# A change to a kernel

A Trainium2 kernel in raw Bass. Each change is traced through the code before it is run; then its result is given, and at the end why.

## The inputs

From the reference program:

~~~python
D_MODEL = 1024
BATCH = 1
SEQ = 256
DEPTH = 2
CHUNK = 64
Q_BLOCK = 128
N_MIXERS = 3
EPS = 1e-6
RET_HEADS = 4
RET_DK = D_MODEL
RET_DV = 2 * D_MODEL
RET_HK = RET_DK // RET_HEADS
RET_HV = RET_DV // RET_HEADS
RET_IN = 2 * RET_DK + 2 * RET_DV
ROPE_BASE = 10000.0
FOX_HEADS = 16
FOX_HD = 64
FOX_W = FOX_HEADS * FOX_HD
FOX_IN = 4 * FOX_W + FOX_HEADS
FOX_FORGET_BIAS = 2.0
GLA_HEADS = 4
GLA_DK = D_MODEL // 2
GLA_DV = D_MODEL
GLA_HK = GLA_DK // GLA_HEADS
GLA_HV = GLA_DV // GLA_HEADS
GLA_RANK = 16
GLA_TAU = 16.0
GLA_IN = 2 * GLA_DK + 2 * GLA_DV + GLA_RANK
MAX_POS_OFFSET = 100000
DEPTH_2 = 1
ATTN_WIDTH = D_MODEL // 2
ATTN_HEADS = 8
ATTN_HEAD_DIM = ATTN_WIDTH // ATTN_HEADS
DILATED_PAIRS = ((128, 1), (512, 4), (2048, 16))
ATTN_BLOCK = 128
ROPE_THETA = 10000.0
HGRN_WIDTH = D_MODEL - ATTN_WIDTH
HGRN_EXPAND = 128
HGRN_HEADS = HGRN_WIDTH // HGRN_EXPAND
HGRN_CHUNK = 16
MIX_WIDTH = ATTN_WIDTH + HGRN_WIDTH
NORM_EPS = 1e-6
_drawn_inputs = setup_inputs
def setup_inputs(seed=0):
    out = dict(first_inputs(seed))
    for name, value in second_inputs(seed + 1).items():
        if name != "x":
            out[name + "_2"] = value
    return out
def setup_inputs(seed=0):
    import zlib
    import numpy as np
    out = dict(_drawn_inputs(seed))
    spreads = {}
    factors = {'norm_g': 4.666,
     'fox_b_f': 3.889,
     'fox_q_gain': 8.0,
     'fox_k_gain': 8.0,
     'final_g': 4.754,
     'norm1_w_2': 4.29,
     'hgrn_norm_w_2': 6.869,
     'norm2_w_2': 4.286,
     'final_norm_w_2': 2.716}
    for name, (base, spread) in spreads.items():
        noise = np.random.default_rng([zlib.crc32(name.encode()), seed]).standard_normal(out[name].shape)
        drawn = base * np.exp(spread * noise) if base else spread * noise
        out[name] = __import__('jax').numpy.asarray(drawn.astype(out[name].dtype))
    for name, factor in factors.items():
        out[name] = (out[name] * factor).astype(out[name].dtype)
    return out
~~~

## The kernel

This version passes the check below. Parts that the changes do not touch are left out, as marked.

~~~python
from contextlib import ExitStack
import concourse.bass as bass
import numpy as np
from concourse import mybir
P = 128
D = 1024
S = 256
EPS = 1e-6
FF = 2816
NEG = -1.0e30
F32 = mybir.dt.float32
F32R = mybir.dt.float32r
# ... lines 13 to 21 left out
def constants():
    t = np.zeros((P, C_END), np.float32)
    i = np.arange(P)
    row, col = i[:, None], i[None, :]
# ... lines 26 to 51 left out
    for n in range(7):
        m = 1 << n
        t[:, C_LVL + 128 * (n + 1):C_LVL + 128 * (n + 2)] = (
            (row // (2 * m) == col // (2 * m)) & (row // m % 2 == 0) & (col // m % 2 == 1))
# ... lines 56 to 65 left out
    def wait_ge(self, sem, n):
        if n > self.passed.get(id(sem), 0):
            self.passed[id(sem)] = n
            self.eng.wait_ge(sem, n)
NR, NH, UW = 8, 3, 1024
def rows_of(W, c0, w, k0, nk):
    return W[k0 * P:(k0 + nk) * P, c0:c0 + w].rearrange("(k p) n -> p k n", p=P)
# ... lines 73 to 90 left out
    after = (-1, 0, 1, 2, 3, 6, 9, 13, 16, 18, 20, 23, 25, 27, 30, 32, 34, 35, 36, 38, 39, 40, 41, 42)
# ... lines 92 to 120 left out
SPLIT_ORDER = [0, 2, 1, 3, 4, 5, 6, 7, 8, 9, 10, 11]
SUMMED = [(0,), (1,), (2, 3), (4, 5), (6, 7)]
VECTOR_ROWS = [4, 4, 7, 7, 7]
def program(nc, x_in, c_in, pos_in, mod_w, mod_b, norm_g, ret_w_in, ret_w_out, fox_w_in, fox_b_f,
            fox_q_gain, fox_k_gain, fox_w_out, final_g, norm1_w, w_in2, lb_logits, hgrn_nw, w_out2,
            norm2_w, w_gate_up, w_down, final_nw, consts, out):
    with ExitStack() as ctx:
        def sb(name, shape, dt=F32):
            return ctx.enter_context(nc.sbuf_tensor(name, shape, dt))
        sig = Signals(lambda name: ctx.enter_context(nc.semaphore(name)))
# ... lines 131 to 133 left out
        ahi = sb("ahi", [P, 30, S], F32R)
        alo = sb("alo", [P, 30, S], F32R)
        x = sb("x", [P, 2, D])
        acc = sb("acc", [P, 3 * D])
        gate = sb("gate", [P, 2, D])
# ... lines 139 to 151 left out
        st = sb("st", [P, 80])
        arena = sb("arena", [P, 13888])
        rowc = sb("rowc", [8, P])
        n1f = sb("n1f", [P, 8])
# ... lines 156 to 166 left out
        T = [ctx.enter_context(nc.psum_tensor(f"T{i}", [P, 512], F32)) for i in range(4)]
        Z = G + T
# ... lines 169 to 171 left out
        def col(t, k):
            return t[:, k:k + 1]
        g_col = cols[:, 0:16].rearrange("p (a k) -> p a k", a=2)
        n1_col, n2_col, hn_col, lb_col = cols[:, 16:24], cols[:, 24:32], cols[:, 32:36], cols[:, 36:44]
# ... lines 176 to 183 left out
        def sums_of(k, a):
            return (G[a] if k == 0 else T[a] if k == 1 else T[2 + k % 2])[:, 256 + a:257 + a]
        stage0 = gate[:, 0, :].rearrange("p (z n) -> p z n", z=4)
        cs = gate[:, 1, 512:1024].rearrange("p (f m n) -> p f m n", f=2, m=2)
# ... lines 188 to 196 left out
        xn1 = acc[:, 0:2048].rearrange("p (m d) -> p m d", m=2)
# ... lines 198 to 208 left out
        f2 = arena[:, 4096:6144].rearrange("p (m d) -> p m d", m=2)
# ... lines 210 to 219 left out
        mix = xn1
        qA = gate[:, 1, :].rearrange("p (b n) -> p b n", b=4)
# ... lines 222 to 224 left out
        PTw = gate[:, 0, :].rearrange("p (r n) -> p r n", r=2)
# ... lines 226 to 244 left out
        bank_of = {}
# ... lines 246 to 253 left out
        def _(e):
# ... lines 255 to 258 left out
            ready = {}
            products_n = [0]
            def bank(name, sem, n, i=None):
                if i is None:
                    i = at[0] % 4
                    at[0] += 1
                if ring[i] is not None:
                    on_.wait_ge(*ring[i])
                ring[i] = (sem, n)
                bank_of[name] = i
                return T[i]
            def products(u, m, accs, a0, first, last):
# ... lines 271 to 274 left out
                for k in range(2):
                    kt = a0 + k
                    on_.wait_ge(*ready[kt, m])
                    ah, al = ahi[:, kt, m * P:(m + 1) * P], alo[:, kt, m * P:(m + 1) * P]
# ... lines 279 to 303 left out
            t = bank("c", sig["cact"], 1)
            e.transpose(t[:, 0:8], rowc[:, :], idf[0:8, 0:8]).then_inc(sig["c_turned"], 1)
            keep_warm(20)
            turns = [0]
# ... lines 308 to 320 stand in the diff
                transposes(T[2 + k % 2], [xn0[:, m, k * P:(k + 1) * P] for m in range(2)], "x0_turned")
            def own_rows(g, i, a):
                r0 = VECTOR_ROWS[g]
                for r in range(r0, 8):
# ... lines 325 to 333 left out
            def summed(k):
                for m in range(2):
                    ready[k, m] = (sig["x0"], k + 1)
# ... lines 337 to 354 left out
            def rows_unit(u, k, columns=(0, 1)):
                on_.wait_ge(sig["used"], item_of[u] + 1)
                on_.wait_ge(*ready[k, 0])
                j = u % NH
                for c in columns:
                    wh, wl = whi[:, j, c * 512:(c + 1) * 512], wlo[:, j, c * 512:(c + 1) * 512]
                    for m in range(2):
                        ah, al = ahi[:, k, m * P:(m + 1) * P], alo[:, k, m * P:(m + 1) * P]
# ... lines 363 to 369 left out
            def turn_rows():
                on_.wait_ge(sig["filled"], 1)
                on_.wait_ge(sig["rows_in"], 16 * 9)
                t = bank("rows", sig["rows_read"], 3)
# ... lines 374 to 398 left out
            def turn_qk(n):
                on_.wait_ge(sig["rope"], 4 * n + 4)
                t = bank(("qk", n), sig["qk"], n + 1)
                transposes(t, [qr[:, n % 2, i * P:(i + 1) * P] for i in range(4)], "qk_turned")
            def scores(h):
                on_.wait_ge(sig["qk"], 6 + 2 * (h // 2))
                t = bank(("scores", h), sig["ST"], h + 1)
# ... lines 406 to 423 left out
            def weigh(h):
                on_.wait_ge(sig["vh"], 2 * h + 2)
                on_.wait_ge(sig["ST"], h + 1)
                t = bank(("weigh", h, 0), sig["normed"], 2 * h + 1)
                e.matmul(t[:, :], ST[:, h, 0:128], vh[:, h % 2, 0, :], start=True, stop=True).then_inc(sig["weigh"], 1)
                t = bank(("weigh", h, 1), sig["normed"], 2 * h + 2)
# ... lines 430 to 432 left out
            def left(tiles, slot, sem, n, at_bank=None):
                on_.wait_ge(sig[sem], n)
                i = lefts[0] = lefts[0] + 1
                t = bank(("left", i), sig["left_lo"], i, at_bank)
                transposes(t, tiles, "left_turned")
                for k in range(2):
                    for m in range(2):
                        ready[slot + k, m] = (sig["left_lo"], i)
# ... lines 441 to 443 left out
            def after_ss(part):
                if part == 0:
                    on_.wait_ge(sig["used"], SS1 + 1)
                    bank("ss1", sig["mod1"], 2)
                t = T[bank_of["ss1"]]
# ... lines 449 to 452 left out
            def gate_rows(layer, item, sums):
                on_.wait_ge(sig["used"], item + 1)
                for n in range(2):
                    t = bank(("gate", layer, n), sig["gate"], 2 * layer + n + 1)
# ... lines 457 to 489 left out
            on_.wait_ge(sig["xn1"], 1)
            for k0 in (0, 4):
                x_turn(xn1, k0, 0)
            t = bank("warm", sig["warm"], 1)
# ... lines 494 to 496 left out
            for n, (k0, m) in zip((0, 1, 2, 3), ((0, 0), (4, 0), (0, 1), (4, 1))):
                x_ready(0, k0, m, n)
            def turn_heads(n):
                m = n % 2
                on_.wait_ge(sig["hd"], n + 1)
                t = bank(("heads", n), sig["heads"], n + 1)
                transposes(t, [hd[:, m, i * P:(i + 1) * P] for i in range(4)], "heads_turned")
            def cum_turn():
                on_.wait_ge(sig["cum_parts"], 6)
                on_.wait_ge(sig["masks"], 1)
                t = bank("cumT", sig["cumT"], 1)
# ... lines 508 to 510 left out
            def cumulate():
                on_.wait_ge(sig["log_f"], 2)
                on_.wait_ge(sig["small_in"], 64)
                t = bank("cum", sig["cum"], 1)
# ... lines 515 to 519 left out
            on_.wait_ge(sig["xn1"], 2)
            for k0 in (0, 4):
                x_turn(xn1, k0, 1)
# ... lines 523 to 530 left out
            t = bank("forget", sig["forget"], 1)
            nhi, nlo = ahi[:, 29, 0:P], ahi[:, 29, P:2 * P]
            for k in range(8):
                on_.wait_ge(*ready[k, 0])
                on_.wait_ge(*ready[k, 1])
                wh, wl = nhi[:, k * 16:(k + 1) * 16], nlo[:, k * 16:(k + 1) * 16]
                e.matmul(t[0:16, 0:S], wh, ahi[:, k, :], start=k == 0, stop=False)
                e.matmul(t[0:16, 0:S], wl, ahi[:, k, :], start=False, stop=False)
                d = e.matmul(t[0:16, 0:S], wh, alo[:, k, :], start=False, stop=k == 7)
            d.then_inc(sig["forget_pe"], 1)
            on_.wait_ge(sig["forget"], 1)
            t = bank("forget_t", sig["forget"], 2)
# ... lines 543 to 573 left out
            def logits(name, groups, g, q, k, off_mask, sums=False):
# ... lines 575 to 579 left out
                t = [bank((name, "logits", g + z), sig[f"{name}_exp"], g + z + 1, z) for z in range(2)]
                for z in range(2):
                    mask_first(t[z], m, off_mask)
                if sums:
                    for i in range(4):
                        for z in range(2):
                            r, h, j = slice(64 * z, 64 * z + 48), heads[z][i // (m + 1)], i % (m + 1)
                            e.matmul(t[z][:, i * P:(i + 1) * P], selb[r, h:h + 1].to_broadcast([48, P]), cumT[r, j * P:(j + 1) * P],
                                     start=False, stop=False)
                for a in range(n):
                    for z in range(2):
                        b, half = heads[z][a] // 2, slice(64 * z, 64 * z + 64)
# ... lines 592 to 594 left out
            def values(name, groups, g, PT, v):
                m, heads = groups[g]
                on_.wait_ge(sig[f"{name}_turned"], g + 1)
                t = bank((name, "values", g), sig[f"{name}_out"], 2 * g + 2, 3)
# ... lines 599 to 603 left out
            def flip(name, g, PB):
                on_.wait_ge(sig[f"{name}_exp"], g + 1)
                t = bank((name, "flip", g), sig[f"{name}_turned"], g + 1, 2)
# ... lines 607 to 629 left out
            for k in range(4):
# ... lines 631 to 634 left out
                elif k == 3:
                    gate_rows(1, GATE1, gate[:, 1, :])
# ... lines 637 to 679 left out
            for n, (k0, m) in zip((4, 5, 6, 7), ((0, 0), (0, 1), (4, 0), (4, 1))):
                x_ready(16, k0, m, n)
            def turn_four(name, n, src, sem, v):
                on_.wait_ge(sig[sem], v)
                t = bank((name, n), sig[name], n + 1)
                transposes(t, [src[:, i * P:(i + 1) * P] for i in range(4)], f"{name}_turned")
            def level(n):
# ... lines 687 to 690 left out
                if n == 8:
                    t = bank("level8", sig["far"], 1)
# ... lines 693 to 696 left out
                for m in range(2):
                    t = bank(("level", n, m), sig["near"], 2 * n + m + 1)
# ... lines 699 to 778 left out
                    left_mix(0, ("win_out", 8), 0)
            for m in range(2):
                freed(0, m, "sgb", m + 1)
            on_.wait_ge(sig["vb"], 2)
# ... lines 783 to 789 stand in the diff
                    if m == 0:
                        d = e.matmul(o, SH[:, 0, h, :], vv[:, 0, :], start=True, stop=True)
                    else:
                        e.matmul(o, SH[:, 1, h, :], vv[:, 0, :], start=True, stop=False)
                        d = e.matmul(o, SH[:, 2, h, :], vv[:, 1, :], start=False, stop=True)
                d.then_inc(sig["hg_values"], 1)
            for n in range(4):
# ... lines 797 to 801 left out
                elif n >= 2:
                    left_mix(2 * n, ("hg_norm", 7))
# ... lines 804 to 813 left out
            for n, (k0, m) in zip((8, 9, 10, 11), ((0, 0), (0, 1), (4, 0), (4, 1))):
                x_ready(22, k0, m, n)
# ... lines 816 to 853 left out
        def _(e):
# ... lines 855 to 864 left out
            def stt(o, a, s, b, op0, op1, name):
                e.scalar_tensor_tensor(out=o, in0=a, scalar=s, in1=b, op0=op0, op1=op1).then_inc(sig[name], 1)
# ... lines 867 to 870 left out
            def item():
# ... lines 872 to 875 left out
                if it[0] == "f":
                    on_.wait_ge(sig["narrow_hi"], 1)
                    tt(ahi[:, 29, P:2 * P], raw_tile(n), ahi[:, 29, 0:P].bitcast(F32), ALU.subtract, "used")
                    return
                if it[0] == "w":
                    j = unit_of[n] % NH
                    on_.wait_ge(sig["hi"], unit_of[n] + 1)
                    tt(wlo[:, j, :], raw_tile(n), whi[:, j, :].bitcast(F32), ALU.subtract, "used")
# ... lines 884 to 886 left out
                o = acc[:, c0:c0 + D] if kind != (1, True) else gate[:, 1, :]
# ... lines 888 to 891 left out
                stt(o, raw_tile(n), col(cact, k), o, ALU.mult, ALU.add, "used")
# ... lines 893 to 900 left out
            def mod_sums(g, r0, r1):
# ... lines 902 to 904 left out
                for r in range(r0, r1):
# ... lines 906 to 911 left out
                    if r == 0:
                        ts(o, a, col(cact, 0), None, ALU.mult, None, "mod_sum")
                    else:
                        stt(o, a, col(cact, r), o, ALU.mult, ALU.add, "macc" if last else "mod_sum")
# ... lines 916 to 920 left out
            def x0_low(k):
                on_.wait_ge(sig["h_hi"], k + 1)
                tt(alo[:, k, :], stage0[:, k % 4, :], ahi[:, k, :].bitcast(F32), ALU.subtract, "x0")
# ... lines 924 to 929 left out
            t = T[bank_of["rows"]]
# ... lines 931 to 938 left out
            tt(n1f[:, :], t[:, 70:78], n1_col, ALU.mult, "rows_read")
# ... lines 940 to 956 left out
            tt(lbs[:, 0, :], lb_col[:, 0:4], lb_col[:, 4:8], ALU.subtract, "rows_read")
            def x_split(n, slot, k0, m, stage):
                p = SPLIT_ORDER.index(n)
                ms = slice(m * P, m * P + P)
                for z in range(2):
                    on_.wait_ge(sig["x_act"], 2 * p + z + 1)
                    copy(ahi[:, slot + k0 + 2 * z:slot + k0 + 2 * z + 2, ms], stage[:, (2 * p + z) % 4, :, :], "x_split")
                for z in range(2):
# ... lines 965 to 970 stand in the diff
                on_.wait_ge(sig["sincos"], 2)
                on_.wait_ge(sig["rope"], 4 * n)
                A = rot[:, 0, :].rearrange("p (b n) -> p b n", n=P)
# ... lines 974 to 982 left out
                tt(o[:, :, 0, :], A4[:, :, 0, :], B4[:, :, 1, :], ALU.subtract, "rope")
                tt(o[:, :, 1, :], B4[:, :, 0, :], A4[:, :, 1, :], ALU.add, "rope")
            def angles(part):
                BIG, PI = 12582912.0, 3.1415925
                if part == 0:
# ... lines 988 to 996 left out
                    ts(tmp_k, tmp_k, BIG, None, ALU.subtract, None, "angle")
                elif part == 1:
                    for i, step in enumerate((6.28125, 1014 * 2.0 ** -19, 2 * np.pi - 6.28125 - 1014 * 2.0 ** -19)):
                        on_.wait_ge(sig["angle"], 4 + i)
                        stt(tmp_r, tmp_k, -step, tmp_r, ALU.mult, ALU.add, "angle")
                else:
# ... lines 1003 to 1005 left out
                    stt(tmp_k, tmp_r, np.pi / 2, tmp_k, ALU.add, ALU.add, "angle")
# ... lines 1007 to 1009 left out
            def scored(h):
                on_.wait_ge(sig["dec_in"], 16)
                on_.wait_ge(sig["scores"], h + 1)
                tt(ST[:, h, :], T[bank_of["scores", h]][:, 0:384], dec[:, h, :], ALU.mult, "ST")
# ... lines 1014 to 1026 left out
            def weighed(h):
                on_.wait_ge(sig["normed"], 2 * h)
                for m in range(2):
                    t = T[bank_of["weigh", h, m]]
# ... lines 1031 to 1039 left out
                for m in range(2):
# ... lines 1041 to 1044 left out
                    stt(st[:, 2 + m:3 + m], mv[:, 0:1], -1.0, mv[:, 1:2], ALU.mult, ALU.mult, "weigh_dve")
            lefts = [0]
            def left_low(slot):
                i = lefts[0] = lefts[0] + 1
                t2 = T[bank_of["left", i]][:, :].rearrange("p (k n) -> p k n", k=2)
                on_.wait_ge(sig["left_hi"], i)
                tt(alo[:, slot:slot + 2, :], t2, ahi[:, slot:slot + 2, :].bitcast(F32), ALU.subtract, "left_lo")
            def after_ss():
                on_.wait_ge(sig["cols1"], 1)
                t = T[bank_of["ss1"]]
                copy(AB[:, 1, 8:16], t[:, 0:8], "mod1")
                stt(AB[:, 1, 0:8], t[:, 8:16], 1.0, g_col[:, 1, :], ALU.add, ALU.mult, "mod1")
# ... lines 1057 to 1073 left out
            def add_gated(i, c, m, b, layer, res, same):
                cs_ = slice(512 * c, 512 * c + 512)
# ... lines 1076 to 1078 left out
                on_.wait_ge(sig["gate"], 2 * layer + 2)
                tt(y, G[2 * c + m][:, :], gate[:, layer, cs_], ALU.mult, f"res{b}")
                on_.wait_ge(sig[f"res{b}"], 2 * i + 1)
                tt(x[:, m, cs_], x[:, m, cs_], y, ALU.add, f"res{b}")
# ... lines 1083 to 1103 left out
            ts(xn1[:, 0, :], x[:, 0, :], col(st, 72), None, ALU.mult, None, "xn1")
# ... lines 1105 to 1107 left out
            x_split(0, 0, 0, 0, stage1)
# ... lines 1109 to 1111 left out
            ts(xn1[:, 1, :], x[:, 1, :], col(st, 73), None, ALU.mult, None, "xn1")
            ring_to(u + 1)
            x_split(2, 0, 0, 1, stage1)
            x_split(1, 0, 4, 0, stage1)
            x_split(3, 0, 4, 1, stage1)
# ... lines 1117 to 1124 left out
            def cum_parts():
# ... lines 1126 to 1129 left out
                ts(n, T[bank_of["cum"]][:, 0:32], -1.0, None, ALU.mult, None, "cum")
# ... lines 1131 to 1133 left out
                tt(by_m[0], by_m[3], part[0], ALU.subtract, "cum_parts")
# ... lines 1135 to 1137 left out
                tt(by_m[1], by_m[0], part[1], ALU.subtract, "cum_parts")
# ... lines 1139 to 1149 left out
            for c in range(4):
# ... lines 1151 to 1157 left out
                if c == 0:
                    on_.wait_ge(sig["forget_pe"], 1)
                    copy(zT, T[bank_of["forget"]][0:16, 0:S], "forget")
# ... lines 1161 to 1163 left out
                if c == 0:
                    on_.wait_ge(sig["forget_pe"], 2)
                    on_.wait_ge(sig["small_in"], 64)
                    tt(fz[:, 0, :].rearrange("p (m n) -> p m n", m=2), T[bank_of["forget_t"]][:, 0:32].rearrange("p (m n) -> p m n", m=2),
                       bc(bf[:, None, :], P, 2, 16), ALU.add, "forget")
                    on_.wait_ge(sig["forget"], 2)
                    stt(fz[:, 1, :], fz[:, 0, :], -1.0, fz[:, 0, :], ALU.mult, ALU.max, "log_f")
                    on_.wait_ge(sig["log_act"], 2)
                    stt(fz[:, 2, :], fz[:, 0, :], 0.0, fz[:, 1, :], ALU.min, ALU.subtract, "log_f")
            def attention(name, groups, PT, out_heads):
                windowed = name == "win"
                def logits(g):
                    n, r = len(groups[g][1]), g % 2
                    t = T[bank_of[name, "logits", g]]
# ... lines 1178 to 1180 left out
                def flip(g):
                    m = groups[g][0]
                    t, o = T[bank_of[name, "flip", g]], PT[:, g % 2, :]
# ... lines 1184 to 1193 left out
                def weighted(g):
                    m, heads = groups[g]
                    n, rs = len(heads), st[:, 52:56]
                    o4 = T[bank_of[name, "values", g]][:, 0:65 * n].rearrange("p (h n) -> p h n", h=n)
# ... lines 1198 to 1232 left out
            for n in range(4):
                ring_to(u + 2)
                u += 1
                if n == 0:
                    gated_fox(1)
# ... lines 1238 to 1251 stand in the diff
            u += 4
            def norm_f():
                v, r1, r2, w = (st[:, z:z + 2] for z in (72, 74, 76, 78))
                sx, sf = (st[:, z:z + 4].rearrange("p (m c) -> p m c", c=2) for z in (64, 68))
                on_.wait_ge(sig["sq1"], 4)
                on_.wait_ge(sig["sf1"], 4)
# ... lines 1258 to 1264 left out
                stt(r2, v, EPS, w, ALU.mult, ALU.add, "norm_f")
# ... lines 1266 to 1269 left out
            def put_h(m):
                on_.wait_ge(sig["norm_f"], 6)
                on_.wait_ge(sig["mix_in"], 32)
                on_.wait_ge(sig["x_turned"], 8)
                stt(x[:, m, :], x[:, m, :], col(st, 74 + m), fg, ALU.mult, ALU.mult, "h")
            def to_tok(name, b):
                for m in range(2):
# ... lines 1277 to 1279 left out
                    ts(tok[:, m, :], G[2 * b + m][:, :], col(st, 76 + m), None, ALU.mult, None, f"{name}_tok")
# ... lines 1281 to 1287 left out
            def level(n):
                if n == 8:
                    return
                for m in range(2):
                    t = T[bank_of["level", n, m]]
# ... lines 1293 to 1324 left out
            def rope_win(c, b):
                for m in range(2):
# ... lines 1327 to 1331 left out
                    stt(A, s, col(st, 76 + m), bc(csb[:, 0, m, None, :], P, 16, 32), ALU.mult, ALU.mult, "win_rope")
                    stt(B, s, col(st, 76 + m), bc(csb[:, 1, m, None, :], P, 16, 32), ALU.mult, ALU.mult, "win_rope")
# ... lines 1334 to 1337 left out
                    on_.wait_ge(sig["wqk_turned"], n - 1)
                    tt(o[:, :, 0, :], A4[:, :, 0, :], B4[:, :, 1, :], ALU.subtract, "win_rope")
                    tt(o[:, :, 1, :], B4[:, :, 0, :], A4[:, :, 1, :], ALU.add, "win_rope")
            for k in range(4):
# ... lines 1342 to 1349 stand in the diff
                on_.wait_ge(sig["res1"], 2 * k + 2)
                tt(f2[:, m, cs_], x[:, m, cs_], fg[:, cs_], ALU.mult, "f_prod")
            for k in range(4):
                ring_to(u + 2)
# ... lines 1354 to 1403 left out
            e.tensor_reduce(s8, TM[0].rearrange("p (h n) -> p h n", h=8), AX.X, ALU.add).then_inc(sig["hg_norm"], 1)
            on_.wait_ge(sig["hg_norm"], 1)
            root(s8, s8, P, "hg_norm", 0, "hg_norm_act", 1)
            on_.wait_ge(sig["hg_norm"], 3)
            for m in range(2):
                t = T[bank_of["hg_values", m]]
                tt(mix[:, m, 512:1024].rearrange("p (h n) -> p h n", h=4), t[:, :].rearrange("p (h n) -> p h n", h=4),
                   bc(s8[:, 4 * m:4 * m + 4, None], P, 4, P), ALU.mult, "hg_norm")
            def left_low_scaled(slot, k):
                i = lefts[0] = lefts[0] + 1
                t = T[bank_of["left", i]]
                on_.wait_ge(sig["left_hi"], i)
                for n in range(2):
                    d = e.scalar_tensor_tensor(out=alo[:, slot + n, :], in0=t[:, n * S:(n + 1) * S], scalar=col(hn_col, k + n),
                                               in1=ahi[:, slot + n, :].bitcast(F32), op0=ALU.mult, op1=ALU.subtract)
                d.then_inc(sig["left_lo"], 1)
            for n in range(4):
# ... lines 1421 to 1424 left out
                elif n == 1:
                    on_.wait_ge(sig["sgb"], 2)
                    for m in range(2):
                        on_.wait_ge(sig["hg_norm"], 4 + m)
                        tt(mix[:, m, 512:1024], mix[:, m, 512:1024], sgb[:, m, :], ALU.mult, "hg_norm")
                else:
                    left_low_scaled(2 * n, 2 * n - 4)
            def add_plain(c, m, b):
                cs_ = slice(512 * c, 512 * c + 512)
                on_.wait_ge(sig["g"], done_at[u_out[c], m])
                on_.wait_ge(sig["h"], 2)
                tt(x[:, m, cs_], G[2 * c + m][:, :], x[:, m, cs_], ALU.add, f"res{b}")
            u_out = {0: u + 1, 1: u + 3}
            ring_to(u + 2)
            ring_to(u + 3)
# ... lines 1440 to 1447 stand in the diff
            u += 4
            def hidden(c, w, ups, first):
                for m in range(2):
                    on_.wait_ge(sig["silu"], 2 * c + m + 1)
                    on_.wait_ge(sig["left_turned"], left_of_hid(c - 2))
                    stt(hid[:, c % 2, m, 0:w], ups[m][:, first:first + w], col(st, 72 + m), sgt[:, c % 2, m, 0:w],
# ... lines 1454 to 1456 left out
                return base + 2 * c + 2 if c >= 0 else 0
            for c in range(6):
                for k in range(4):
# ... lines 1460 to 1467 stand in the diff
                        on_.wait_ge(sig["sq2"], 4)
                        tt(r, sx[:, :, 0], sx[:, :, 1], ALU.add, "rms2")
                        on_.wait_ge(sig["rms2"], 1)
# ... lines 1471 to 1494 left out
            for m in range(2):
# ... lines 1496 to 1500 left out
                for c in range(2):
                    cs_ = slice(512 * c, 512 * c + 512)
                    stt(xn1[:, m, cs_], x[:, m, cs_], col(st, 72 + m), fn[:, cs_], ALU.mult, ALU.mult, "out")
        @block.scalar
        def _(e):
            on_ = Once(e)
            def act(o, a, f, name=None, scale=1.0, bias=0.0, accum=None):
                if accum is not None:
                    d = e.activation(o, a, f, scale=scale, bias=bias, accum_out=accum)
                elif f == ACT.Copy:
                    d = e.activation(o, a, f, scale=scale)
                else:
                    d = e.activation(o, a, f, scale=scale, bias=bias)
                if name:
                    d.then_inc(sig[name], 1)
            done = [0]
            def ring_to(u):
                while done[0] <= item_of[u]:
# ... lines 1519 to 1523 left out
                    if items[n][0] == "f":
                        act(ahi[:, 29, 0:P], raw_tile(n), ACT.Copy, "narrow_hi")
# ... lines 1526 to 1529 left out
                    act(whi[:, v % NH, :], raw_tile(n), ACT.Copy, "hi")
            def x_act(n, stage, k0, f, scale, shift=None):
                p = SPLIT_ORDER.index(n)
                t = T[bank_of["x", n]]
                on_.wait_ge(sig["x_turned"], n + 1)
                for z in range(2):
                    on_.wait_ge(sig["x_split"], 4 * (p - 2) + 3 + z)
                    for i in range(2):
# ... lines 1538 to 1543 stand in the diff
            lefts = [0]
            def left_high(slot):
                i = lefts[0] = lefts[0] + 1
                on_.wait_ge(sig["left_turned"], i)
                act(ahi[:, slot:slot + 2, :], T[bank_of["left", i]][:, :].rearrange("p (k n) -> p k n", k=2), ACT.Copy, "left_hi")
# ... lines 1549 to 1551 left out
            act(cact[:, :], T[bank_of["c"]][:, 0:8], ACT.Silu, "cact")
            for m in range(2):
                on_.wait_ge(sig[f"x_in{m}"], 16)
                act(xn0[:, m, :], x[:, m, :], ACT.Square, "sq", accum=st[:, m:m + 1])
            on_.wait_ge(sig["rms"], 1)
            act(st[:, 0:2], st[:, 0:2], ACT.Sqrt, "rms_act")
            def normal(k0):
                on_.wait_ge(sig["rms"], 2)
                for m in range(2):
                    act(xn0[:, m, k0 * P:(k0 + 4) * P], x[:, m, k0 * P:(k0 + 4) * P], ACT.Copy, "xn", scale=col(st, m))
            def x0_high(k):
# ... lines 1563 to 1565 left out
                act(stage0[:, k % 4, :], T[2 + k % 2][:, 0:256], ACT.Identity, "h_in", scale=col(AB[:, 0, :], k), bias=col(AB[:, 0, :], 8 + k))
                on_.wait_ge(sig["h_in"], k + 1)
                act(ahi[:, k, :], stage0[:, k % 4, :], ACT.Copy, "h_hi")
# ... lines 1569 to 1580 left out
            def mod_scale(layer):
                return lambda k: col(AB[:, layer, :], k)
            def mod_shift(layer):
                return lambda k: col(AB[:, layer, :], 8 + k)
            stage1 = acc[:, 2048:3072].rearrange("p (z n s) -> p z n s", z=4, n=2)
            def values_of(h, c, b):
                on_.wait_ge(sig["g"], c)
                on_.wait_ge(sig["weigh"], 2 * h - 2)
                for m in range(2):
                    act(vh[:, h % 2, m, :], G[2 * b + m][:, :], ACT.Copy, "vh")
# ... lines 1591 to 1598 left out
            gates_of(0, T[0:2])
            ring_to(14)
            e.dma_start(dec, consts[:, C_DEC:C_DEC + 1536].rearrange("p (h n) -> p h n", h=4)).then_inc(sig["dec_in"], 16)
            def turned_qk(n):
# ... lines 1603 to 1606 left out
                act(o[:, 4 * (c % 2):4 * (c % 2) + 4, m * P:(m + 1) * P], T[bank_of["qk", n]][:, :].rearrange("p (b n) -> p b n", b=4),
                    ACT.Copy, "qk")
            u = 12
            for c in range(4):
                for k in range(4):
# ... lines 1612 to 1615 left out
                    elif c == 0 and k == 2:
                        on_.wait_ge(sig["rows_read"], 4)
                        act(lbs[:, 1, :], lbs[:, 0, :], ACT.Sigmoid, "lb", scale=-1.0)
# ... lines 1619 to 1629 left out
            def normalise(h):
                for m in range(2):
                    on_.wait_ge(sig["weigh_dve"], 10 * h + 8 + 2 * m)
                    on_.wait_ge(sig["left_turned"], 2 * h - 2)
                    act(on[:, h % 2, m, :], T[bank_of["weigh", h, m]][:, :], ACT.Identity, "normed",
                        scale=st[:, 21 + 2 * m:22 + 2 * m], bias=st[:, 2 + m:3 + m])
# ... lines 1636 to 1653 left out
            def gate_copies(layer):
                for n in range(2):
                    on_.wait_ge(sig["gate_rows"], 2 * layer + n + 1)
                    act(gate[:, layer, 512 * n:512 * n + 512], T[bank_of["gate", layer, n]][:, :], ACT.Copy, "gate")
            def square(c, m, b, n):
                cs_ = slice(512 * c, 512 * c + 512)
                on_.wait_ge(sig[f"res{b}"], n)
                act(xn1[:, m, cs_], x[:, m, cs_], ACT.Square, f"sq{b}", accum=st[:, 64 + 2 * m + c:65 + 2 * m + c])
# ... lines 1662 to 1680 left out
            x_act(0, stage1, 0, ACT.Identity, mod_scale(1), mod_shift(1))
# ... lines 1682 to 1685 left out
            x_act(2, stage1, 0, ACT.Identity, mod_scale(1), mod_shift(1))
            x_act(1, stage1, 4, ACT.Identity, mod_scale(1), mod_shift(1))
            x_act(3, stage1, 4, ACT.Identity, mod_scale(1), mod_shift(1))
            def heads(n):
# ... lines 1690 to 1692 left out
                act((qF, kF)[c // 2][:, 4 * (c % 2):4 * (c % 2) + 4, m * P:(m + 1) * P],
                    T[bank_of["heads", n]][:, :].rearrange("p (b n) -> p b n", b=4), ACT.Copy, "heads", scale=gains[:, c // 2:c // 2 + 1])
            u += 2
            for c in range(4):
                for k in range(4):
# ... lines 1698 to 1701 left out
                    if c == 1 and k == 3:
# ... lines 1703 to 1705 left out
                        act(cumT[0:112, :], T[bank_of["cumT"]][0:112, 0:S], ACT.Copy, "cumT")
# ... lines 1707 to 1709 left out
                for m in range(2):
                    on_.wait_ge(sig["head_rms"], 4 * c + m - 3)
                    act(PBf[:, m, :], G[2 * (c % 2) + m][:, :], ACT.Square, "head_sq")
                on_.wait_ge(sig["head_rms"], 4 * c + 3)
                act(st[:, 24:40], st[:, 24:40], ACT.Sqrt, "head_act")
                if c == 0:
                    on_.wait_ge(sig["log_f"], 1)
                    act(fz[:, 1, :], fz[:, 1, :], ACT.Exp, "log_act", scale=-1.0)
                    on_.wait_ge(sig["log_act"], 1)
                    act(fz[:, 1, :], fz[:, 1, :], ACT.Ln, "log_act", bias=ones[:, 0:1])
            def weights_of(name, groups, PB, steps):
                for what, g in steps:
# ... lines 1722 to 1725 left out
                    t = T[bank_of[name, "logits", g]]
                    on_.wait_ge(sig[f"{name}_max"], g + 1)
                    on_.wait_ge(sig[f"{name}_flip"], g - 1)
                    for k in range(n):
                        act(PB[:, r, k * nk:(k + 1) * nk], t[:, k * nk:(k + 1) * nk], ACT.Exp,
                            f"{name}_exp" if k == n - 1 else None, bias=col(st, 44 + 4 * r + k))
# ... lines 1732 to 1740 left out
            def fox_va(c, b):
                on_.wait_ge(sig["g"], done_at[u - 1, 1])
                on_.wait_ge(sig["v_one"], 1)
                for m in range(2):
                    act(va[:, m, 8 * c:8 * c + 8, 0:64], G[2 * b + m][:, :].rearrange("p (h n) -> p h n", h=8), ACT.Copy, "va")
            def fox_silu(c, b):
                on_.wait_ge(sig["g"], done_at[u - 1, 1])
                on_.wait_ge(sig["x_split"], 16)
# ... lines 1749 to 1769 left out
            for n in range(4):
                ring_to(u + 2)
                u += 1
# ... lines 1773 to 1783 stand in the diff
                m = 1 << (n - 1)
                qn, qi = (n + 1) % 2, n % 2
                kn, ki = n % 2, (n - 1) % 2
# ... lines 1787 to 1791 left out
                act(q4[qn][:, :, 0, :], q4[qi][:, :, 0, :], ACT.Copy, "hg_act")
                act(k4[kn][:, :, 1, :], k4[ki][:, :, 1, :], ACT.Copy, "hg_act")
            def from_four(name, n, o, f, scale=1.0):
                on_.wait_ge(sig[f"{name}_turned"], n + 1)
                act(o, T[bank_of[name, n]][:, :].rearrange("p (h n) -> p h n", h=4), f, name, scale=scale)
# ... lines 1797 to 1806 stand in the diff
                    ring_to(u + 2)
                    u += 1
# ... lines 1809 to 1817 stand in the diff
                if k == 0:
                    on_.wait_ge(sig["norm_f"], 3)
                    act(st[:, 74:76], st[:, 72:74], ACT.Sqrt, "norm_f_act")
                    on_.wait_ge(sig["norm_f"], 5)
# ... lines 1822 to 1851 left out
            for m in range(2):
                act(vaw[:, m, :, 0:64], G[m][:, :].rearrange("p (h n) -> p h n", h=8), ACT.Copy, "vaw", scale=col(st, 76 + m))
            steps = attention_steps(len(WIN))
            for k in range(4):
                ring_to(u + 2)
                u += 1
                if k == 0:
                    on_.wait_ge(sig["level"], 17)
                    act(SH[:, 1, :, :], T[bank_of["level8"]][:, :].rearrange("p (h n) -> p h n", h=4), ACT.Copy, "far")
                weights_of("win", WIN, PBw, steps[k])
            on_.wait_ge(sig["g"], done_at[u - 1, 1])
            for m in range(2):
                act(vb[:, m, :], G[2 + m][:, :], ACT.Copy, "vb", scale=col(st, 76 + m))
# ... lines 1865 to 1872 left out
            for m in range(2):
                act(sgb[:, m, :], G[m][:, :], ACT.Silu, "sgb", scale=col(st, 76 + m))
            for m in range(2):
                on_.wait_ge(sig["hg_values"], m + 1)
                act(TM[0][:, 512 * m:512 * m + 512], T[bank_of["hg_values", m]][:, :], ACT.Square, "hg_sq")
            on_.wait_ge(sig["hg_norm"], 2)
            act(st[:, 56:64], st[:, 56:64], ACT.Sqrt, "hg_norm_act")
            def left_high_scaled(slot, k):
                i = lefts[0] = lefts[0] + 1
                t = T[bank_of["left", i]]
                on_.wait_ge(sig["left_turned"], i)
                for n in range(2):
                    act(ahi[:, slot + n, :], t[:, n * S:(n + 1) * S], ACT.Copy, "left_hi" if n else None, scale=col(hn_col, k + n))
            for n in range(4):
                ring_to(u + 2)
                u += 1
                if n == 0:
                    left_high(2)
                elif n >= 2:
# ... lines 1892 to 1899 stand in the diff
            on_.wait_ge(sig["h"], 2)
            e.dma_start(fn, final_nw.rearrange("(a n) -> a n", a=1).partition_broadcast(P).rearrange("p a n -> p (a n)")).then_inc(sig["fn_in"], 16)
            for c in range(6):
                for k in range(4):
# ... lines 1904 to 1911 stand in the diff
                            square(k, m, 2, 2 * k + m + 1)
                    if c == 0 and k == 2:
                        on_.wait_ge(sig["rms2"], 2)
                        act(st[:, 72:74], st[:, 72:74], ACT.Sqrt, "rms2_act")
# ... lines 1916 to 1921 left out
                for m in range(2):
                    act(sgt[:, c % 2, m, 0:w], G[m][:, 0:w], ACT.Silu, "silu", scale=col(st, 72 + m))
# ... lines 1924 to 1941 left out
            e.dma_start(out_v[:, 0, 512:1024], xn1[:, 0, 512:1024]).then_inc(sig["stored"], 16)
            root(1, 3, 5)
            on_.wait_ge(sig["out"], 4)
            e.dma_start(out_v[:, 1, 512:1024], xn1[:, 1, 512:1024]).then_inc(sig["stored"], 16)
        @block.gpsimd
        def _(e):
# ... lines 1948 to 1980 left out
            fill(gate[:, 1, :], 0.0, "acc_zero")
            on_.wait_ge(sig["acc_zero"], 2)
            e.dma_start(gate[0:1, 1, :], mod_b[1:2, 2 * D:3 * D]).then_inc(sig["acc_in"], 16)
# ... lines 1984 to 1994 left out
        def _(e):
# ... lines 1996 to 2016 left out
            e.dma_start(out_v[:, 0, 0:512], xn1[:, 0, 0:512]).then_inc(sig["stored"], 16)
            on_.wait_ge(sig["out"], 3)
            e.dma_start(out_v[:, 1, 0:512], xn1[:, 1, 0:512]).then_inc(sig["stored"], 16)
# ... lines 2020 to 2039 left out
~~~

## The check

Each version is built for the chip and then run in the instruction-level simulator with its race detector on. The run must end, and the outputs must be finite and agree with the reference within bounds. A version can fail by a data race, a semaphore race, a deadlock, NaN or inf, wrong values, a read of memory that it has not written, or a refusal by the build. The simulator fills memory that was never written with NaN and refuses most reads of bytes that still belong to an earlier tile.

## Change 1, to the kernel above

~~~diff
--- before.py
+++ after.py
@@ -308,13 +308,13 @@
             def x_turn(src, k0, m):
                 n = turns[0]
                 turns[0] += 1
-                t = bank(("x", n), sig["x_act"], 2 * SPLIT_ORDER.index(n) + 2)
+                p = SPLIT_ORDER.index(n)
+                t = bank(("x", n), *((sig["x_act"], 2 * p + 2) if n < 4 else (sig["x_split"], 4 * p + 4)))
                 transposes(t, [src[:, m, k * P:(k + 1) * P] for k in range(k0, k0 + 4)], "x_turned")
             def x_ready(slot, k0, m, n):
                 p = SPLIT_ORDER.index(n)
-                for z in range(2):
-                    for k in range(2):
-                        ready[slot + k0 + 2 * z + k, m] = (sig["x_split"], 4 * p + 3 + z)
+                for k in range(4):
+                    ready[slot + k0 + k, m] = (sig["x_split"], 4 * p + (3 + k // 2 if n < 4 else 1 + k))
             def turn_x0(k):
                 on_.wait_ge(sig["xn"], 2 if k < 4 else 4)
                 on_.wait_ge(sig["h_in"], k - 1)
@@ -783,7 +783,7 @@
             on_.wait_ge(sig["near"], 16)
             on_.wait_ge(sig["far"], 1)
             for m in range(2):
-                t = bank(("hg_values", m), sig["hg_norm"], 4 + m)
+                t = bank(("hg_values", m), sig["hg_norm"], 4 + m, 1 + m)
                 for h in range(4):
                     vv = vb[:, :, h * P:(h + 1) * P]
                     o = t[:, h * P:(h + 1) * P]
@@ -965,6 +965,13 @@
                     b = slot + k0 + 2 * z
                     on_.wait_ge(sig["x_split"], 4 * p + 1 + z)
                     tt(alo[:, b:b + 2, ms], stage[:, (2 * p + z) % 4, :, :], ahi[:, b:b + 2, ms].bitcast(F32), ALU.subtract, "x_split")
+            def x_low(n, slot, k0, m, scale):
+                p = SPLIT_ORDER.index(n)
+                t, ms = T[bank_of["x", n]], slice(m * P, m * P + P)
+                for k in range(4):
+                    on_.wait_ge(sig["x_act"], 2 * p + k // 2 + 1)
+                    b = slot + k0 + k
+                    stt(alo[:, b, ms], t[:, k * P:(k + 1) * P], scale(k0 + k), ahi[:, b, ms].bitcast(F32), ALU.mult, ALU.subtract, "x_split")
             stage1 = acc[:, 2048:3072].rearrange("p (z n s) -> p z n s", z=4, n=2)
             def rope(n, src):
                 m = n % 2
@@ -1238,14 +1245,13 @@
                 elif n < 3:
                     left_low(10 + 2 * n)
             u_out = {0: u + 1, 1: u + 3}
-            stage2 = gate[:, 0, :].rearrange("p (z n s) -> p z n s", z=4, n=2)
             ring_to(u + 2)
             ring_to(u + 3)
             add_gated(0, 0, 0, 1, 1, sgf, -1)
             add_gated(1, 0, 1, 1, 1, sgf, -1)
             ring_to(u + 4)
-            x_split(4, 16, 0, 0, stage2)
-            x_split(5, 16, 0, 1, stage2)
+            x_low(4, 16, 0, 0, lambda k: col(n1f, k))
+            x_low(5, 16, 0, 1, lambda k: col(n1f, k))
             ring_to(u + 5)
             add_gated(2, 1, 0, 1, 1, sgf, 0)
             add_gated(3, 1, 1, 1, 1, sgf, 1)
@@ -1342,8 +1348,8 @@
                 ring_to(u + 2)
                 u += 1
                 if k == 0:
-                    x_split(6, 16, 4, 0, stage2)
-                    x_split(7, 16, 4, 1, stage2)
+                    x_low(6, 16, 4, 0, lambda k: col(n1f, k))
+                    x_low(7, 16, 4, 1, lambda k: col(n1f, k))
                 c, m = k // 2, k % 2
                 cs_ = slice(512 * c, 512 * c + 512)
                 on_.wait_ge(sig["mix_in"], 32)
@@ -1440,8 +1446,8 @@
             add_plain(0, 0, 2)
             add_plain(0, 1, 2)
             ring_to(u + 4)
-            x_split(8, 22, 0, 0, stage2)
-            x_split(9, 22, 0, 1, stage2)
+            x_low(8, 22, 0, 0, lambda k: col(n2_col, k))
+            x_low(9, 22, 0, 1, lambda k: col(n2_col, k))
             ring_to(u + 5)
             add_plain(1, 0, 2)
             add_plain(1, 1, 2)
@@ -1460,8 +1466,8 @@
                     ring_to(u + 2)
                     u += 1
                     if c == 0 and k == 0:
-                        x_split(10, 22, 4, 0, stage2)
-                        x_split(11, 22, 4, 1, stage2)
+                        x_low(10, 22, 4, 0, lambda k: col(n2_col, k))
+                        x_low(11, 22, 4, 1, lambda k: col(n2_col, k))
                     if c == 0 and k == 2:
                         r = st[:, 72:74]
                         sx = st[:, 64:68].rearrange("p (m c) -> p m c", c=2)
@@ -1538,6 +1544,12 @@
                         k = 2 * z + i
                         act(stage[:, (2 * p + z) % 4, i, :], t[:, k * P:(k + 1) * P], f, "x_act" if i else None,
                             scale=scale(k0 + k), bias=shift(k0 + k) if shift else 0.0)
+            def x_high(n, slot, k0, m, scale):
+                p = SPLIT_ORDER.index(n)
+                t, ms = T[bank_of["x", n]], slice(m * P, m * P + P)
+                on_.wait_ge(sig["x_turned"], n + 1)
+                for k in range(4):
+                    act(ahi[:, slot + k0 + k, ms], t[:, k * P:(k + 1) * P], ACT.Copy, "x_act" if k % 2 else None, scale=scale(k0 + k))
             def sqrt_table():
                 on_.wait_ge(sig["filled"], 2)
                 act(spare[:, 0:1], ones[:, 0:1], ACT.Sqrt)
@@ -1773,11 +1785,10 @@
                 if n in (1, 2):
                     left_high(10 + 2 * n)
             sqrt_table()
-            stage2 = gate[:, 0, :].rearrange("p (z n s) -> p z n s", z=4, n=2)
             ring_to(u + 4)
             on_.wait_ge(sig["rows_read"], 3)
-            x_act(4, stage2, 0, ACT.Copy, lambda k: col(n1f, k))
-            x_act(5, stage2, 0, ACT.Copy, lambda k: col(n1f, k))
+            x_high(4, 16, 0, 0, lambda k: col(n1f, k))
+            x_high(5, 16, 0, 1, lambda k: col(n1f, k))
             ring_to(u + 5)
             u += 4
             def unchanged(n):
@@ -1797,10 +1808,16 @@
             def turned_win(n):
                 m = n % 2
                 from_four("wqk", n, (qA, kA)[n // 2][:, :, m * P:(m + 1) * P], ACT.Copy, (0.125, 1.0)[n // 2])
+            def square_f(k):
+                c, m = k // 2, k % 2
+                cs_ = slice(512 * c, 512 * c + 512)
+                on_.wait_ge(sig["f_prod"], k + 1)
+                on_.wait_ge(sig["sq1"], k + 1)
+                act(xn1[:, m, cs_], f2[:, m, cs_], ACT.Square, "sf1", accum=st[:, 68 + 2 * m + c:69 + 2 * m + c])
             ring_to(u + 2)
             u += 1
-            x_act(6, stage2, 4, ACT.Copy, lambda k: col(n1f, k))
-            x_act(7, stage2, 4, ACT.Copy, lambda k: col(n1f, k))
+            x_high(6, 16, 4, 0, lambda k: col(n1f, k))
+            x_high(7, 16, 4, 1, lambda k: col(n1f, k))
             on_.wait_ge(sig["left_turned"], 12)
             for k in range(4):
                 if k:
@@ -1809,9 +1826,9 @@
                 c, m = k // 2, k % 2
                 cs_ = slice(512 * c, 512 * c + 512)
                 square(c, m, 1, 2 * k + 2)
-                on_.wait_ge(sig["f_prod"], k + 1)
-                on_.wait_ge(sig["sq1"], k + 1)
-                act(xn1[:, m, cs_], f2[:, m, cs_], ACT.Square, "sf1", accum=st[:, 68 + 2 * m + c:69 + 2 * m + c])
+                if k:
+                    square_f(k - 1)
+            square_f(3)
             for k in range(4):
                 ring_to(u + 2)
                 u += 1
@@ -1892,8 +1909,8 @@
                     left_high_scaled(2 * n, 2 * n - 4)
             sqrt_table()
             ring_to(u + 4)
-            x_act(8, stage2, 0, ACT.Copy, lambda k: col(n2_col, k))
-            x_act(9, stage2, 0, ACT.Copy, lambda k: col(n2_col, k))
+            x_high(8, 22, 0, 0, lambda k: col(n2_col, k))
+            x_high(9, 22, 0, 1, lambda k: col(n2_col, k))
             ring_to(u + 5)
             u += 4
             on_.wait_ge(sig["win_flip"], len(WIN))
@@ -1904,8 +1921,8 @@
                     ring_to(u + 2)
                     u += 1
                     if c == 0 and k == 0:
-                        x_act(10, stage2, 4, ACT.Copy, lambda k: col(n2_col, k))
-                        x_act(11, stage2, 4, ACT.Copy, lambda k: col(n2_col, k))
+                        x_high(10, 22, 4, 0, lambda k: col(n2_col, k))
+                        x_high(11, 22, 4, 1, lambda k: col(n2_col, k))
                         on_.wait_ge(sig["left_turned"], 16)
                     if c == 0 and k < 2:
                         for m in range(2):
~~~

### Trace

1. The hunks, in order.
- `x_turn` (TensorE): for n ≥ 4 the bank's release becomes `x_split` ≥ 4p+4 instead of `x_act` ≥ 2p+2.
- `x_ready`: for n ≥ 4 the `ready` value becomes 4p+1+k.
- `hg_values`: the bank is fixed to T[1+m].
- New `x_low` (VectorE): four `stt` reading `T[bank_of["x", n]]` and `ahi`, writing `alo`, waiting on `x_act`, incrementing `x_split`.
- VectorE: `stage2` is removed, and `x_split(4..11)` becomes `x_low(4..11)` over four hunks.
- New `x_high` (ScalarE): four `act` Copy from the same T bank into `ahi`, incrementing `x_act` at k = 1 and 3.
- ScalarE: `stage2` is removed, and `x_act(4..11)` becomes `x_high(4..11)`.
- `square_f` is factored out and issued one trip later.

2. Semaphore counts. `SPLIT_ORDER.index(n)` equals n for n ≥ 4. The old `x_act` increments under `"x_act" if i else None`, twice per call. `x_high` increments under `"x_act" if k % 2`, also twice. The old `x_split` makes two copies and two `tt`, four increments. `x_low` makes four `stt`, four increments. After n = 0..3, `x_act` = 8 and `x_split` = 16. Call n = 4 brings `x_act` to 9, 10 and `x_split` to 17..20. Call n = 11 brings them to 23, 24 and 45..48. The release value 4p+4 is 20 at n = 4 and 48 at n = 11, both reached. Each semaphore still has a single incrementing engine.

3. `x_ready`. For n < 4, 4p+3+k//2 gives the old 4p+3+z. For n = 4, slot 16, k0 = 0, `ready[16..19, 0]` = 17, 18, 19, 20. The `stt` for k writes `alo[:, 16+k, ms]` as increment 17+k. It issues after `x_act` ≥ 2p+k//2+1, which marks `ahi[:, 16+k]` as written: ScalarE's queue is a strict FIFO and the increment sits on the second `act` of each pair. So `products` sees both `ahi` and `alo` complete.

4. The T bank shared by `x_high` and `x_low`. In the old code only ScalarE read `T[bank_of["x", n]]`; VectorE read the SBUF `stage`. Both engines now read the PSUM bank. Is VectorE held until ScalarE is done with it? Run n = 4, p = 4.
- ScalarE waits `x_turned` ≥ 5, then issues four `act`: k = 0 reads `t[:, 0:128]`, k = 1 reads `t[:, 128:256]` and sets `x_act` = 9, k = 2 reads `t[:, 256:384]`, k = 3 reads `t[:, 384:512]` and sets 10.
- No wait stands between these four.
- VectorE: `on_.wait_ge(sig["x_act"], 2 * p + k // 2 + 1)` is 9 for k = 0 and k = 1, and 10 for k = 2 and k = 3.

At `x_act` = 9, VectorE starts `stt` on `t[:, 0:128]` and `t[:, 128:256]` while ScalarE goes straight on to `t[:, 256:384]` and `t[:, 384:512]`. `T[i]` is `[P, 512]` F32, which is 2 KiB per partition, exactly one bank. Both engines span all 128 partitions, so all four quadrants.

The Trainium skill, "PSUM — Partial Sum Buffer", states that two engines on one bank and quadrant at once collide. That includes a ScalarE read against a VectorE read, and disjoint columns do not help; the guard must be by bank, not by address. `x_high` has dropped the `x_split` wait that `x_act` carried, and that wait concerned the stage slot of p−2 in any case. No line orders ScalarE's k = 2, 3 against VectorE's k = 0, 1.

The passing `left_low` differs: it waits on `left_hi` ≥ i, incremented by the last ScalarE read of that bank. `left_low_scaled` does likewise through `"left_hi" if n else None`.

A middle call, n = 7, has thresholds 15 and 16. The last, n = 11, has 23 and 24. Both have the same gap. The accesses are unordered whatever the timing, first at `x_low(4, 16, 0, 0, ...)`.

5. Does TensorE overwrite the bank early? `bank` waits on `ring[i]` = (`x_split`, 4p+4), the last `stt`. That `stt` itself follows `x_act` ≥ 2p+2, so both readers have finished. This suspicion closes on the new release value.

6. Can the later release deadlock? TensorE's next user of the bank of n = 4 now needs VectorE to reach `x_low(4)`. `x_low` stands where `x_split` stood and needs only `x_act`, which needs `x_turned`. With the ring advancing by one per call, turns 4, 5, 6, 7 take different banks unless other `bank` calls come between. The lines placing those turns are left out.

7. The writes to `ahi` moved from VectorE to ScalarE. Slots 16..23 and 22..29 are now written after `x_turned` ≥ n+1. `x_turned` comes from a TensorE transpose issued after earlier matmul readers of those slots, such as `nhi` in `ahi[:, 29]`. The old VectorE copy hung on the same chain through `x_act`. Any later readers of the earlier contents lie in lines that are left out.

8. Operands and values.
- The `stt` has one PSUM tensor input, one SBUF tensor input (`ahi` bitcast F32) and an SBUF pointer scalar, the form of `left_low_scaled`.
- `act` Copy with a pointer scale into F32R `ahi` is the form of `left_high_scaled`.
- `n1f` is written on VectorE by `tt(n1f[:, :], ..., "rows_read")` long before, and ScalarE keeps `rows_read` ≥ 3.
- `n2_col` is `cols[:, 24:32]`, with indices k0+k in 0..7.
- `alo` = t·scale − `ahi`, the same quantity as stage − `ahi`.
- No memory is added.

9. `hg_values` on T[1], T[2]. With `i` given, `bank` still waits on `ring[i]` and records (`hg_norm`, 4+m). `at[0]` no longer advances by two, so later banks shift, but `bank_of` carries the index to the readers and each reuse waits on its `ring` entry. ScalarE's Square of these banks precedes VectorE's read through `hg_norm_act`. The printed lines show no fault in this hunk.

10. `square_f`. The ScalarE order is square(0), square(1), square_f(0), square(2), square_f(1), square(3), square_f(2), square_f(3). `square_f(k)` waits `f_prod` ≥ k+1 and `sq1` ≥ k+1, so its write of `xn1[:, m, cs_]` follows the square of the same slice. `sf1` still reaches 4 for `norm_f`. `f_prod` depends on `res1` and `mix_in`, not on `sf1`, so the delay adds no cycle.

11. Weighing. The counts, ready values, bank release, operands and `square_f` close on quoted lines. Steps 6 and 7 rest partly on omitted lines and show no fault in the printed ones. Step 4 stands on printed lines: VectorE's first two reads of the T bank wait for `x_act` ≥ 2p+1 only, while ScalarE still has two reads of that bank to make. It is unordered on every schedule and is met at n = 4, before the `hg_values` change. The forecast is a PSUM bank conflict reported as a data race.

Verdict before the run: it fails with a data race (chance of passing: 12 in 100).

### Result

The version failed with a data race.

~~~text
PsumBankConflict: PSUM bank conflict (core 0): DVE READ(T2) and the earlier Activation READ(T2) both use PSUM bank 6, partitions 0-31, and nothing orders them: the earlier instruction is Activation instruction #284 and engine DVE is only synchronized with Activation instructions through #282.
Prior Instruction I-6175 : ACT Activation out=[dt.float32r@ahi_set+4864:[[7680, 128], [1, 128]]] in=[dt.float32@T2_set+384:[[512, 128], [1, 128]], 0, dt.float32@n1f_set+3:[[8, 128], [1, 1]], 0] func=ActivationFunctionType.Copy  update:S[x_act]++1
Current Instruction I-4862 : DVE TensorScalarPtr wait:S[x_act]>=9 out=[dt.float32r@alo_set+4096:[[7680, 128], [1, 128]]] in=[dt.float32@T2_set:[[512, 128], [1, 128]], dt.float32@n1f_set:[[8, 128], [1, 1]], dt.float32@ahi_set+4096:[[7680, 128], [1, 128]]] op0=AluOpType.mult reverse0=False op1=AluOpType.subtract reverse1=False apply_transpose=False is_tensor_scalar_addr=False is_scalar_tensor_tensor=True is_tensor_tensor_scan=False negate_second_output=False  update:S[x_split]++1
~~~

## Trying a fix

Step 4 found this. The `wait:S[x_act]>=9` is `x_low` at n = 4, k = 0; instruction #284 is `x_high`'s k = 3 read, at `T2_set+384`. VectorE must wait for 2p+2, the count set by ScalarE's last read, for every k.

~~~diff
--- before.py
+++ after.py
@@ -970,5 +970,5 @@
                 t, ms = T[bank_of["x", n]], slice(m * P, m * P + P)
                 for k in range(4):
-                    on_.wait_ge(sig["x_act"], 2 * p + k // 2 + 1)
+                    on_.wait_ge(sig["x_act"], 2 * p + 2)
                     b = slot + k0 + k
                     stt(alo[:, b, ms], t[:, k * P:(k + 1) * P], scale(k0 + k), ahi[:, b, ms].bitcast(F32), ALU.mult, ALU.subtract, "x_split")
~~~

For n = 4 the wait becomes 10, and for n = 11 it becomes 24; both counts are reached, and each marks the last ScalarE read of the bank. All eight calls share the line. `x_split` counts and values stay. `x_high` waits for nothing from `x_low`, so no cycle arises from the edit. The remaining risk is a fault that this one hid, in the fixed `hg_values` banks or the earlier `ahi` writes, where omitted lines matter. Chance of passing: 83 in 100.

The patched version passed the check.

The pass confirms that a wait for ScalarE's last read of the bank, at every k, clears the report; the patched version was not run on a chip. The patch cures the fault with no more order than the bank needs. It gives up the overlap of the first two `stt` of each call with ScalarE's last two reads, and keeps the rest of the change. The `hg_values` and `square_f` hunks were not tested alone.

## Why change 1 failed

The rule comes from the Trainium skill, "PSUM — Partial Sum Buffer": two engines may not use one bank and quadrant at once, read against read and disjoint columns included. In the passing kernel the printed VectorE lines of `x_split` read `stage` in SBUF, so of these two engines only ScalarE read the bank for the split.

A run on a chip is exposed as well: by that page, where the two reads overlap in time, the overlap raises `PSUM_COLLISION`, status 1004, and colliding reads mostly return wrong data (not run).

The trace in hindsight. Step 4 decided it and holds. Steps 6 and 7 rested on left-out lines: the placing of the turns, and later readers of the old `ahi` slots. Step 9 also depended on omitted `bank` calls. The patched version changes one wait inside `x_low` and passes with everything else in place, so in this check the later bank release does not deadlock, and no race was reported for the ScalarE writes to `ahi`, the fixed `hg_values` banks or the delayed `square_f`. The trace named no second fault, and the run showed none.

To carry over. When a change removes an SBUF stage so that ScalarE and VectorE both read one PSUM tile, check that a chain of waits orders every access of the one, read or write, against every access of the other to the same bank and quadrant. Where the first engine waits for nothing from the second, as `x_high` here, the second engine's first access must wait for the first engine's last. A wait per column range is then not enough, even between two reads.
